# A change to a kernel

A Trainium2 kernel in Tile for eight cores. Each change is traced through the code before it is run; then its result is given, and at the end why.

## The inputs

From the reference program:

~~~python
D_MODEL = 1024
BATCH = 1
SEQ = 512
DEPTH = 1
CHUNK = 64
HEAD_DIM = 64
A_HEADS = 8
A_LEFT_CHUNKS = 8
A_BAND = (A_LEFT_CHUNKS + 1) * CHUNK
A_MAX_REL = 128
B_Q_HEADS = 8
B_KV_HEADS = 2
B_GROUP = B_Q_HEADS // B_KV_HEADS
B_WINDOW = 128
B_BAND_CHUNKS = B_WINDOW // CHUNK
B_BAND = B_BAND_CHUNKS * CHUNK
D_A = A_HEADS * HEAD_DIM
D_BQ = B_Q_HEADS * HEAD_DIM
D_BKV = B_KV_HEADS * HEAD_DIM
N_BRANCH = 2
D_IN = 3 * D_A + D_BQ + 2 * D_BKV + N_BRANCH * D_MODEL
D_FF = ((8 * D_MODEL // 3 + 255) // 256) * 256
ROPE_THETA = 10000.0
RMS_EPS = 1e-6
FFN_RES = 0.5
NEG_INF = -1e30
kernel_name = "hybrid_chunked_relbias_swa_sink_macaron"
_drawn_inputs = setup_float32
def setup_float32(seed: int = 0) -> dict:
    key = jax.random.key(0)
    ks = jax.random.split(key, 16)
    f32 = jnp.float32
    def w(k, shape, fan_in):
        return jax.random.normal(k, shape, f32) * (fan_in ** -0.5)
    def gain(k):
        return 1.0 + 0.02 * jax.random.normal(k, (DEPTH, D_MODEL), f32)
    return {
        "x": jax.random.normal(ks[0], (BATCH, SEQ, D_MODEL), f32),
        "g_ffn1": gain(ks[1]),
        "w_ffn1_gu": w(ks[2], (DEPTH, D_MODEL, 2 * D_FF), D_MODEL),
        "w_ffn1_down": w(ks[3], (DEPTH, D_FF, D_MODEL), D_FF),
        "g_mix": gain(ks[4]),
        "w_in": w(ks[5], (DEPTH, D_MODEL, D_IN), D_MODEL),
        "a_rel_bias": 0.5 * jax.random.normal(ks[6], (DEPTH, A_HEADS, 2 * A_MAX_REL + 1), f32),
        "b_sinks": jax.random.normal(ks[7], (DEPTH, B_Q_HEADS), f32),
        "w_branch_a": w(ks[8], (DEPTH, D_A, D_MODEL), D_A),
        "w_branch_b": w(ks[9], (DEPTH, D_BQ, D_MODEL), D_BQ),
        "w_out": w(ks[10], (DEPTH, D_MODEL, D_MODEL), D_MODEL),
        "g_ffn2": gain(ks[11]),
        "w_ffn2_gu": w(ks[12], (DEPTH, D_MODEL, 2 * D_FF), D_MODEL),
        "w_ffn2_down": w(ks[13], (DEPTH, D_FF, D_MODEL), D_FF),
        "g_final": 1.0 + 0.02 * jax.random.normal(ks[14], (D_MODEL,), f32),
    }
def setup_float32(seed=0):
    import zlib
    import numpy as np
    out = dict(_drawn_inputs(seed))
    spreads = {}
    factors = {'g_ffn1': 6.101, 'g_mix': 8.0, 'b_sinks': 8.0, 'g_ffn2': 7.181, 'g_final': 2.873}
    for name, (base, spread) in spreads.items():
        noise = np.random.default_rng([zlib.crc32(name.encode()), seed]).standard_normal(out[name].shape)
        drawn = base * np.exp(spread * noise) if base else spread * noise
        out[name] = __import__('jax').numpy.asarray(drawn.astype(out[name].dtype))
    for name, factor in factors.items():
        out[name] = (out[name] * factor).astype(out[name].dtype)
    return out
def setup_inputs():
    return {k: jnp.asarray(v).astype(jnp.bfloat16) for k, v in setup_float32(0).items()}
~~~

## The kernel

This version passes the check below.

~~~python
import numpy as np
import concourse.bass as bass
import concourse.tile as tile
from concourse import mybir
BF = mybir.dt.bfloat16
F16 = mybir.dt.float16
F32 = mybir.dt.float32
I32 = mybir.dt.int32
AF = mybir.ActivationFunctionType
AL = mybir.AluOpType
GROUPS = [list(range(8))]
CORES = ("core_a", "core_b", "hbm")
D, S, HB = 1024, 512, 256
FF, FC = 2816, 352
NEG = -1e30
RSQRT_MAGIC = 1597463007.0
PS_SCALE = 1.0 / 16.0
def input_shard_spec():
    return {
        "w_ffn1_down": (None, CORES, None),
        "w_ffn2_down": (None, CORES, None),
        "a_rel_bias": (None, CORES, None),
        "b_sinks": (None, CORES),
        "w_branch_a": (None, None, CORES),
        "w_branch_b": (None, None, CORES),
        "w_out": (None, CORES, None),
    }
TP, TC, TS, TE = 0, 64, 64 + 512, 64 + 1024
def _tables():
    t = np.zeros((128, TE + 32), np.float32)
    for i in range(32):
        t[64 + i + 32, TP + i] = -1.0
        t[64 + i, TP + i + 32] = 1.0
    inv = 10000.0 ** (-np.arange(32, dtype=np.float32) / 32)
    ang = np.arange(512, dtype=np.float32)[None, :] * inv[:, None].astype(np.float32)
    t[64:96, TC:TC + 512] = np.cos(ang)
    t[96:128, TC:TC + 512] = np.cos(ang)
    t[64:96, TS:TS + 512] = np.sin(ang)
    t[96:128, TS:TS + 512] = np.sin(ang)
    for p in range(128):
        t[p, TE + p % 32] = 1.0
    return t.astype(np.float16)
def kernel(tc, ins, outs):
    nc = tc.nc
    out = outs[0]
    x = ins["x"]
    tab_d = nc.inline_tensor(_tables(), name="const_tables")
    with (
        tc.sbuf_pool(name="cst", bufs=1) as cst,
        tc.sbuf_pool(name="big", bufs=1) as big,
        tc.sbuf_pool(name="wk", bufs=2) as wk,
        tc.psum_pool(name="ps", bufs=8) as ps,
        tc.tile_pool(name="dr", bufs=1, space=bass.MemoryType.DRAM) as dr,
    ):
        pid = nc.sync.partition_id()
        def bank(shape=(128, 512), dt=F32):
            return ps.tile(list(shape), dt, name="bk", tag="bk")
        P2 = range(2)
        a2a_src = [[[big.tile([128, 8, 4, 32], F16, name=f"as{s}{h}{p}") for p in P2] for h in P2] for s in range(3)]
        a2a_dst = [[[big.tile([128, 8, 128], F16, name=f"ad{s}{h}{p}") for p in P2] for h in P2] for s in range(3)]
        ag_src = [[[cst.tile([128, 4, 32], F16, name=f"gs{s}{h}{p}") for p in P2] for h in P2] for s in range(2)]
        ag_dst = [[[big.tile([128, 8, 128], F16, name=f"gd{s}{h}{p}") for p in P2] for h in P2] for s in range(2)]
        r_src = [[cst.tile([128, 32], F32, name=f"rs{s}{h}") for h in P2] for s in range(2)]
        r_dst = [[big.tile([128, 8, 32], F32, name=f"rd{s}{h}") for h in P2] for s in range(2)]
        o_src = [cst.tile([128, 256], F16, name=f"os{h}") for h in P2]
        o_dst = [big.tile([128, 8, 256], F16, name=f"od{h}") for h in P2]
        y_src = [cst.tile([128, 256], BF, name=f"ys{h}") for h in P2]
        y_dst = [big.tile([128, 8, 256], BF, name=f"yd{h}") for h in P2]
        shared = [t[:] for g in (a2a_dst + ag_dst) for l in g for t in l] + [t[:] for g in (r_dst + [o_dst, y_dst]) for t in g]
        with tc.collective(replica_groups=GROUPS, shared_outs=shared, sems=30) as cc, tc.manual_schedule():
            sem_i = [0]
            def exch(dst, src, **kw):
                sem = cc.sems[sem_i[0]]
                sem_i[0] += 1
                inc = cc.remote_dma_broadcast_einops(dst, src, remote_sem=sem, **kw)
                cc.wait_inc(sem, inc, acquire=[dst])
            nc.scalar.preload_act_table(AF.Silu)
            gl1 = cst.tile([8, 128], BF, name="gl1")
            gl = cst.tile([24, 128], BF, name="gl")
            sinkb = cst.tile([128, 1], BF, name="sinkb")
            x_sb = [big.tile([128, D], BF, name=f"x{t}") for t in range(4)]
            xr = x[0].rearrange("(t p) d -> p t d", p=128)
            nc.scalar.dma_start(out=gl1[:], in_=ins["g_ffn1"][0].rearrange("(k p) -> k p", p=128))
            nc.scalar.dma_start(out=x_sb[0][:], in_=xr[:, 0, :])
            nc.scalar.dma_start(out=x_sb[1][:], in_=xr[:, 1, :])
            def hold(dma, inst):
                tc.add_manual_dep(dma.ins, inst.ins.name, mybir.DependencyInfo(mybir.DependencyClass.Sync, mybir.DependencyReason.DATA), reason="pace")
            class GU:
                def __init__(self, w, tiles):
                    self.v = w[0].rearrange("(k p) (e f) -> p k e f", p=128, e=2)
                    self.t = tiles
                def load(self, c, after=None):
                    for e in P2:
                        d = nc.sync.dma_start(out=self.t[c][:, :, e, :], in_=self.v[:, 2 * c:2 * c + 2, e, bass.ds(pid * FC, FC)])
                        if after is not None:
                            hold(d, after)
                def w(self, k, e, j, n):
                    return self.t[k // 2][:, k % 2, e, j * 128:j * 128 + n]
            wdn_t = big.tile([128, 3, D], BF, name="wdn")
            def load_dn(w, after=None):
                wt = wdn_t
                for d in (
                    nc.sync.dma_start(out=wt[:, 0:2, :], in_=w[0, 0:256, :].rearrange("(k p) n -> p k n", p=128)),
                    nc.sync.dma_start(out=wt[0:96, 2, :], in_=w[0, 256:352, :]),
                ):
                    if after is not None:
                        hold(d, after)
                return wt
            wgu_t = [big.tile([128, 2, 2, FC], BF, name=f"wgu{c}") for c in range(4)]
            w1 = GU(ins["w_ffn1_gu"], wgu_t)
            w2 = GU(ins["w_ffn2_gu"], wgu_t)
            w1.load(0)
            w1.load(1)
            w1.load(2)
            w1.load(3)
            for t in (2, 3):
                nc.sync.dma_start(out=x_sb[t][:], in_=xr[:, t, :])
            wd1 = load_dn(ins["w_ffn1_down"])
            xo = cst.tile([64, D], BF, name="xo")
            xv = x[0].rearrange("(h r i) d -> h r i d", h=2, r=8)
            for h in P2:
                nc.sync.dma_start(out=xo[h * 32:(h + 1) * 32, :], in_=xv[h, bass.ds(pid, 1), :, :])
            for i, nm in enumerate(("g_mix", "g_ffn2")):
                nc.sync.dma_start(out=gl[i * 8:(i + 1) * 8, :], in_=ins[nm][0].rearrange("(k p) -> k p", p=128))
            nc.sync.dma_start(out=gl[16:24, :], in_=ins["g_final"].rearrange("(k p) -> k p", p=128))
            nc.sync.dma_start(out=sinkb[:], in_=ins["b_sinks"][0:1, 0:1].to_broadcast([128, 1]))
            win = [big.tile([128, 8, 128], BF, name=f"win{i}") for i in range(5)]
            wv = ins["w_in"][0].rearrange("(k p) n -> p k n", p=128)
            kvh = pid // 4
            def load_win(i, after=None):
                pieces = {
                    0: ((0, 64, pid * 64), (64, 64, pid * 64 + 1536)),
                    1: ((0, 64, pid * 64 + 512), (64, 64, kvh * 64 + 2048)),
                    2: ((0, 64, pid * 64 + 1024), (64, 64, kvh * 64 + 2176)),
                    3: ((0, 128, pid * 128 + 2304),),
                    4: ((0, 128, pid * 128 + 3328),),
                }[i]
                for off, n, src in pieces:
                    d = nc.sync.dma_start(out=win[i][:, :, off:off + n], in_=wv[:, :, bass.ds(src, n)])
                    if after is not None:
                        hold(d, after)
            load_win(0)
            tab = cst.tile([128, TE + 32], F16, name="tab")
            nc.sync.dma_start(out=tab[:], in_=tab_d[:, :])
            perm = tab[64:128, TP:TP + 64]
            sel = tab[:, TE:TE + 32]
            cos, sin = tab[64:128, TC:TC + 512], tab[64:128, TS:TS + 512]
            rb = ins["a_rel_bias"]
            rext = dr.tile([1, 640], BF, name="rext")
            r0 = rb[0, 0:1, 256:257]
            rx = lambda a, ap: bass.AP(rext[:].tensor, rext[0:1, a:a + 1].offset, ap)
            nc.sync.dma_start(out=rext[:, 0:256], in_=rb[0, 0:1, 1:257])
            nc.sync.dma_start(out=rx(256, [[1, 384], [1, 1]]), in_=bass.AP(r0.tensor, r0.offset, [[0, 384], [1, 1]]))
            btr = cst.tile([128, 512], BF, name="btr")
            identb = cst.tile([128, 128], BF, name="identb")
            ident = cst.tile([128, 128], F16, name="ident")
            identf = cst.tile([128, 128], F32, name="identf")
            ones = cst.tile([128, 128], BF, name="ones")
            onesf = cst.tile([128, 128], F32, name="onesf")
            nc.gpsimd.memset(ones[:], 1.0)
            nc.gpsimd.affine_select(out=identb[:], in_=ones[:], compare_op=AL.is_equal, fill=0.0, base=0, pattern=[[-1, 128]], channel_multiplier=1)
            warm = cst.tile([128, 512], BF, name="warm")
            nc.vector.memset(warm[:], 0.0)
            nc.vector.memset(onesf[:], 1.0)
            nc.vector.tensor_copy(out=ident[:], in_=identb[:])
            nc.vector.tensor_copy(out=identf[:], in_=identb[:])
            maskb = cst.tile([128, 256], BF, name="maskb")
            nc.vector.memset(maskb[:], 0.0)
            nc.vector.memset(maskb[:, 0:64], NEG)
            nc.vector.memset(maskb[64:128, 64:128], NEG)
            nc.vector.memset(maskb[0:64, 192:256], NEG)
            def keep_warm(n):
                t = bank()
                for _ in range(n):
                    nc.tensor.matmul(t[:], warm[:, 0:128], warm[:], start=True, stop=True)
            keep_warm(8)
            gt1 = cst.tile([128, 8], F32, name="gt1")
            gt = cst.tile([128, 24], F32, name="gt")
            def gcol(i, p):
                return gt[:, (i - 1) * 8 + 4 * p:(i - 1) * 8 + 4 * p + 4].unsqueeze(2).to_broadcast([128, 4, 32])
            def rsqrt_steps(y_ap, ss_ap, shape):
                xm = wk.tile(shape, F32, name="xm")
                y = wk.tile(shape, F32, name="ry")
                a = wk.tile(shape, F32, name="ra")
                v = nc.vector
                al = 64.0 / 9.0
                return [
                    lambda: v.tensor_scalar(out=xm[:], in0=ss_ap, scalar1=al / D, scalar2=al * 1e-6, op0=AL.mult, op1=AL.add),
                    lambda: v.tensor_scalar(out=y[:].bitcast(I32), in0=xm[:].bitcast(I32), scalar1=-0.5, scalar2=RSQRT_MAGIC, op0=AL.mult, op1=AL.add),
                    lambda: v.tensor_tensor(out=a[:], in0=y[:], in1=y[:], op=AL.mult),
                    lambda: v.tensor_tensor(out=xm[:], in0=a[:], in1=xm[:], op=AL.mult),
                    lambda: v.scalar_tensor_tensor(out=a[:], in0=xm[:], scalar=-10.0 / 3.0, in1=xm[:], op0=AL.add, op1=AL.mult),
                    lambda: v.scalar_tensor_tensor(out=y_ap, in0=a[:], scalar=5.0, in1=y[:], op0=AL.add, op1=AL.mult),
                ]
            def run(*fs):
                r = None
                for f in fs:
                    r = f()
                return r
            xT = [big.tile([128, 8, HB], F16, name=f"xT{h}") for h in P2]
            Rx = [big.tile([128, HB], F32, name=f"Rx{h}") for h in P2]
            def x_transpose(h, c):
                tp = bank((128, 4, 256), BF)
                for j in range(4):
                    for t in P2:
                        k = 4 * c + j
                        nc.tensor.transpose(tp[:, j, t * 128:(t + 1) * 128], x_sb[2 * h + t][:, k * 128:(k + 1) * 128], identb[:])
                def ev(j):
                    k = 4 * c + j
                    if c == 0:
                        nc.vector.tensor_scalar(out=xT[h][:, k, :], in0=tp[:, j, :], scalar1=gt1[:, k:k + 1], scalar2=None, op0=AL.mult)
                    else:
                        nc.scalar.activation(xT[h][:, k, :], tp[:, j, :], AF.Copy, scale=gt1[:, k:k + 1])
                return [lambda j=j: ev(j) for j in range(4)]
            def x_squares(h, t):
                if t == 0:
                    xss[h] = wk.tile([128, 2], F32, name="ssx")
                junk = wk.tile([128, D], BF, name="junk")
                nc.scalar.activation(junk[:], x_sb[2 * h + t][:], AF.Square, accum_out=xss[h][:, t:t + 1])
            xss = [None, None]
            def x_newton(h):
                rs = wk.tile([128, 2], F32, name="rsx")
                return rs, rsqrt_steps(rs[:], xss[h][:], [128, 2])
            def x_diag(rs):
                dg = wk.tile([128, 2, 128], F32, name="dgx")
                nc.vector.tensor_scalar(out=dg[:, 0, :], in0=identf[:], scalar1=rs[:, 0:1], scalar2=None, op0=AL.mult)
                nc.scalar.activation(dg[:, 1, :], identf[:], AF.Copy, scale=rs[:, 1:2])
                return dg
            def x_scale_bcast(h, dg):
                rp = bank()
                nc.tensor.matmul(rp[:, 0:256], onesf[:], dg[:].rearrange("p a b -> p (a b)"), start=True, stop=True)
                if h == 0:
                    nc.vector.tensor_copy(out=Rx[h][:], in_=rp[:, 0:256])
                else:
                    nc.scalar.copy(Rx[h][:], rp[:, 0:256])
            def ffn_mm(wgu, j, e, uT, ks, tile_=None):
                n = min(128, FC - j * 128)
                t = bank() if tile_ is None else tile_
                for k in ks:
                    nc.tensor.matmul(t[0:n, 0:HB], wgu.w(k, e, j, n), uT(k), start=k == 0, stop=k == 7)
                return t
            def act_tile():
                return [wk.tile([128, HB], F16, name=f"act{j}") for j in range(3)]
            def ffn_ev(g, u, j, R, act, sr_eng=None):
                n = min(128, FC - j * 128)
                gn = wk.tile([128, HB], F32, name="gn")
                sg = wk.tile([128, HB], F32, name="sg")
                sr = wk.tile([128, HB], F32, name="sr")
                def f_gn():
                    nc.vector.tensor_tensor(out=gn[0:n], in0=g[0:n, 0:HB], in1=R[0:n], op=AL.mult)
                    nc.scalar.activation(sg[0:n], gn[0:n], AF.Silu)
                def f_sr():
                    (sr_eng or nc.vector).tensor_tensor(out=sr[0:n], in0=sg[0:n], in1=R[0:n], op=AL.mult)
                def f_act():
                    return nc.vector.tensor_tensor(out=act[j][0:n], in0=u[0:n, 0:HB], in1=sr[0:n], op=AL.mult)
                return f_gn, f_sr, f_act
            def send_a2a(s, h, p):
                exch(a2a_dst[s][h][p][:], a2a_src[s][h][p][:].rearrange("p s k i -> p s (k i)"), rearrange="R p S f -> S p R f")
            def ffn_down(s, h, p, wdn, act, weave=(), hook=None):
                weave = list(weave)
                ts = [bank() for _ in range(4)]
                if p == 0:
                    order = [(kt, j) for kt in range(3) for j in range(4)]
                else:
                    order = [(kt, j) for j in range(4) for kt in range(3)]
                for i, (kt, j) in enumerate(order):
                    if i == 8 and hook is not None:
                        hook()
                    n = min(128, FC - kt * 128)
                    nc.tensor.matmul(ts[j][:, 0:HB], wdn[0:n, kt, (4 * p + j) * 128:(4 * p + j + 1) * 128], act[kt][0:n], start=kt == 0, stop=kt == 2)
                src = a2a_src[s][h][p]
                for j in range(4):
                    o, i = src[:, :, j, :], ts[j][:, 0:HB].rearrange("p (s i) -> p s i", s=8)
                    if j % 2:
                        for _ in range(3):
                            if weave:
                                weave.pop(0)()
                        last = nc.vector.tensor_scalar(out=o, in0=i, scalar1=PS_SCALE, scalar2=None, op0=AL.mult)
                    else:
                        nc.scalar.activation(o, i, AF.Copy, scale=PS_SCALE)
                run(*weave)
                send_a2a(s, h, p)
                return last
            hT = [[cst.tile([128, 4, 32], F32, name=f"hT{h}{p}") for p in P2] for h in P2]
            sqs = {}
            def tree(s, h, p, pe=False):
                res = 0.5 if s == 1 else 0.5 / PS_SCALE
                r = a2a_dst[s][h][p]
                hf = hT[h][p][:].rearrange("p k i -> p (k i)")
                v = nc.vector
                if pe:
                    t3 = bank()
                    for k in range(8):
                        nc.tensor.matmul(t3[:, 0:128], ident[:], r[:, k, :], start=k == 0, stop=k == 7)
                    steps = []
                else:
                    t1 = wk.tile([128, 4, 128], F16, name="t1")
                    t2 = wk.tile([128, 2, 128], F16, name="t2")
                    t3 = wk.tile([128, 128], F32, name="t3")
                    steps = [
                        lambda: v.tensor_tensor(out=t1[:], in0=r[:, 0:4, :], in1=r[:, 4:8, :], op=AL.add),
                        lambda: v.tensor_tensor(out=t2[:], in0=t1[:, 0:2, :], in1=t1[:, 2:4, :], op=AL.add),
                        lambda: v.tensor_tensor(out=t3[:], in0=t2[:, 0, :], in1=t2[:, 1, :], op=AL.add),
                    ]
                sq = wk.tile([128, 4, 32], BF, name=f"sq{p}")
                sqs[(s, h, p)] = sq
                def f_h():
                    i = v.scalar_tensor_tensor(out=hf, in0=t3[:, 0:128], scalar=res, in1=hf, op0=AL.mult, op1=AL.add)
                    nc.scalar.activation(sq[:].rearrange("p k i -> p (k i)"), hf, AF.Square)
                    return i
                def f_ag():
                    i = v.tensor_tensor(out=ag_src[s][h][p][:], in0=hT[h][p][:], in1=gcol(s + 1, p), op=AL.mult)
                    exch(ag_dst[s][h][p][:], ag_src[s][h][p][:].rearrange("p k i -> p (k i)"), repeat="R p f -> S p R f")
                    return i
                steps.append(f_h)
                if s < 2:
                    steps.append(f_ag)
                return steps
            def sums(s, h):
                ss = bank()
                for k in range(8):
                    nc.tensor.matmul(ss[:, 0:32], ones[:], sqs[(s, h, k // 4)][:, k % 4, :], start=k == 0, stop=k == 7)
                return ss
            def newton(s, h, ss):
                st = rsqrt_steps(r_src[s][h][:], ss[:, 0:32], [128, 32])
                def f_send():
                    i = st[-1]()
                    exch(r_dst[s][h][:], r_src[s][h][:], repeat="R p f -> S p R f")
                    return i
                return st[:-1] + [f_send]
            def R_of(s, h):
                return r_dst[s][h][:].rearrange("p r i -> p (r i)")
            def gathered(s, h):
                return lambda k: ag_dst[s][h][k // 4][:, :, (k % 4) * 32:(k % 4 + 1) * 32]
            QK = [big.tile([128, 2, HB], F16, name=f"QK{h}") for h in P2]
            QKB = [big.tile([128, 2, HB], F16, name=f"QKB{h}") for h in P2]
            V = [big.tile([128, 2, 128], F16, name=f"V{h}") for h in P2]
            gate = [[None, None], [None, None]]
            def w_mm(h, i, t=None, ks=range(8)):
                t = bank() if t is None else t
                u = gathered(0, h)
                for k in ks:
                    nc.tensor.matmul(t[:, 0:HB], win[i][:, k, :], u(k), start=k == 0, stop=k == 7)
                return t
            def qk_ev(h, q, k):
                return [
                    (lambda i=i, t=t: nc.vector.tensor_tensor(out=QK[h][:, i, :], in0=t[:, 0:HB], in1=R_of(0, h), op=AL.mult))
                    for i, t in ((0, q), (1, k))
                ]
            def rope_mul(h):
                hs = slice(h * HB, (h + 1) * HB)
                qc = wk.tile([128, 2, HB], F16, name="qc")
                qs = wk.tile([128, 2, HB], F16, name="qs")
                nc.vector.tensor_tensor(out=qc[64:128], in0=QK[h][64:128], in1=cos[:, hs].unsqueeze(1).to_broadcast([64, 2, HB]), op=AL.mult)
                nc.vector.tensor_tensor(out=qs[64:128], in0=QK[h][64:128], in1=sin[:, hs].unsqueeze(1).to_broadcast([64, 2, HB]), op=AL.mult)
                return qc, qs
            def rope_mm(h, qc, qs):
                t = bank()
                nc.tensor.matmul(t[64:128, :], ident[64:128, 64:128], qc[64:128].rearrange("p a b -> p (a b)"), start=True, stop=False)
                nc.tensor.matmul(t[64:128, :], perm, qs[64:128].rearrange("p a b -> p (a b)"), start=False, stop=True)
                nc.scalar.copy(QKB[h][64:128].rearrange("p a b -> p (a b)"), t[64:128, :])
            def v_ev(h, t):
                vts = wk.tile([128, HB], F16, name="vts")
                nc.vector.tensor_tensor(out=vts[:], in0=t[:, 0:HB], in1=R_of(0, h), op=AL.mult)
                return vts
            def v_tr(h, vts):
                vp = bank((128, 2, 128), F16)
                for j in P2:
                    nc.tensor.transpose(vp[:, j, :], vts[:, j * 128:(j + 1) * 128], ident[:])
                nc.scalar.copy(V[h][:], vp[:])
            def gate_ev(h, e, t):
                gn = wk.tile([128, HB], F32, name="gn")
                gt_t = cst.tile([128, HB], F16, name=f"gate{h}{e}")
                nc.vector.tensor_tensor(out=gn[:], in0=t[:, 0:HB], in1=R_of(0, h), op=AL.mult)
                nc.scalar.activation(gt_t[:], gn[:], AF.Tanh, scale=0.5)
                gate[h][e] = gt_t
            nsink = cst.tile([128, 1], F32, name="nsink")
            bt = cst.tile([128, 512], BF, name="bt")
            sbB = [cst.tile([128, 257], F32, name=f"sbB{t}") for t in range(4)]
            def attn_consts():
                nc.vector.tensor_scalar(out=nsink[:], in0=sinkb[:], scalar1=-1.0, scalar2=None, op0=AL.mult)
                for t in range(4):
                    n = 128 if t == 0 else 256
                    nc.vector.tensor_copy(out=sbB[t][:, n:n + 1], in_=nsink[:])
                bl = btr[:, 511:512]
                nc.vector.tensor_scalar(out=bt[:], in0=bass.AP(bl.tensor, bl.offset, [list(bl.ap[0]), [-1, 512]]), scalar1=8.0, scalar2=None, op0=AL.mult)
                nc.vector.memset(bt[0:64, 448:512], NEG)
            class Unit:
                def __init__(self, t, br):
                    self.t, self.br, self.h = t, br, t // 2
                    self.k0 = 0 if br == 0 else max(0, t - 1)
                    self.nk = t + 1 - self.k0
                    self.n = self.nk * 128
                def s(self):
                    src = QK if self.br == 0 else QKB
                    pr = slice(self.br * 64, self.br * 64 + 64)
                    self.sp = bank()
                    qs = slice((self.t % 2) * 128, (self.t % 2) * 128 + 128)
                    kt = self.k0
                    while kt <= self.t:
                        hh = kt // 2
                        ke = min(self.t + 1, 2 * hh + 2)
                        nc.tensor.matmul(self.sp[:, (kt - self.k0) * 128:(ke - self.k0) * 128], src[self.h][pr, 0, qs], src[hh][pr, 1, (kt % 2) * 128:(kt % 2) * 128 + (ke - kt) * 128], start=True, stop=True)
                        kt = ke
                def mx(self):
                    n = self.n
                    self.nm = wk.tile([128, 1], F32, name=f"nm{self.br}")
                    if self.br == 0:
                        self.sb = wk.tile([128, 512], F32, name="sb")
                        b_ap = bt[:, 512 - n:512]
                    else:
                        self.sb = sbB[self.t]
                        b_ap = maskb[:, 256 - n:256]
                    nc.vector.tensor_tensor_reduce(out=self.sb[:, 0:n], in0=self.sp[:, 0:n], in1=b_ap, scale=-0.125, scalar=(3e38 if self.br == 0 else nsink[:]), op0=AL.add, op1=AL.min, accum_out=self.nm[:])
                def ex(self):
                    n = self.n + self.br
                    self.p = wk.tile([128, 513], F16, name=f"p{self.br}")
                    self.sm = wk.tile([128, 1], F32, name=f"sm{self.br}")
                    return nc.scalar.activation(self.p[:, 0:n], self.sb[:, 0:n], AF.Exp, bias=self.nm[:], scale=-1.0, accum_out=self.sm[:])
                def nr(self):
                    rc = wk.tile([128, 1], F32, name=f"rc{self.br}")
                    self.pn = wk.tile([128, 512], F16, name=f"pn{self.br}")
                    nc.vector.reciprocal(out=rc[:], in_=self.sm[:])
                    nc.vector.tensor_scalar(out=self.pn[:, 0:self.n], in0=self.p[:, 0:self.n], scalar1=rc[:], scalar2=None, op0=AL.mult)
                def tr(self, eng):
                    pt = bank((128, 4, 128), F16)
                    for j in range(self.nk):
                        nc.tensor.transpose(pt[:, j, :], self.pn[:, j * 128:(j + 1) * 128], ident[:])
                    self.pts = wk.tile([128, 4, 128], F16, name=f"pts{self.br}")
                    if eng is nc.scalar:
                        eng.copy(self.pts[:, 0:self.nk, :], pt[:, 0:self.nk, :])
                    else:
                        eng.tensor_copy(out=self.pts[:, 0:self.nk, :], in_=pt[:, 0:self.nk, :])
                def pv(self, o):
                    pr = slice(self.br * 64, self.br * 64 + 64)
                    tl = self.t % 2
                    for j in range(self.nk):
                        kt = self.k0 + j
                        nc.tensor.matmul(o[pr, tl * 128:(tl + 1) * 128], V[kt // 2][:, kt % 2, self.br * 64:self.br * 64 + 64], self.pts[:, j, :], start=j == 0, stop=j == self.nk - 1)
            def attn_out(h, o):
                i = nc.scalar.copy(o_src[h][:], o[:, 0:HB])
                exch(o_dst[h][:], o_src[h][:], repeat="R p f -> S p R f")
                return i
            def branch_mm(h, mid=None):
                g = o_dst[h]
                ya, yb = bank(), bank()
                for r in range(8):
                    if r == 4 and mid is not None:
                        mid()
                    nc.tensor.matmul(ya[:, 0:HB], wbr[0:64, r, :], g[0:64, r, :], start=r == 0, stop=r == 7)
                    nc.tensor.matmul(yb[:, 0:HB], wbr[64:128, r, :], g[64:128, r, :], start=r == 0, stop=r == 7)
                ma = wk.tile([128, HB], F16, name="ma")
                mb = wk.tile([128, HB], F16, name="mb")
                mg = wk.tile([128, HB], F16, name="mg")
                return mg, [
                    lambda: nc.vector.scalar_tensor_tensor(out=ma[:], in0=gate[h][0][:], scalar=1.0, in1=ya[:, 0:HB], op0=AL.add, op1=AL.mult),
                    lambda: nc.vector.scalar_tensor_tensor(out=mb[:], in0=gate[h][1][:], scalar=1.0, in1=yb[:, 0:HB], op0=AL.add, op1=AL.mult),
                    lambda: nc.vector.tensor_tensor(out=mg[:], in0=ma[:], in1=mb[:], op=AL.add),
                ]
            def w_out(h, mg):
                tiles = []
                for q in range(4):
                    t = bank((128, 2, HB))
                    for j in P2:
                        nc.tensor.matmul(t[:, j, :], wo[:, (2 * q + j) * 128:(2 * q + j + 1) * 128], mg[:], start=True, stop=True)
                    tiles.append(t)
                done = []
                def ev():
                    p = len(done)
                    src = a2a_src[1][h][p]
                    for q in P2:
                        o = src[:, :, 2 * q:2 * q + 2, :].rearrange("p s j i -> p j s i")
                        i = tiles[2 * p + q][:].rearrange("p j (s i) -> p j s i", s=8)
                        if q:
                            last = nc.vector.tensor_copy(out=o, in_=i)
                        else:
                            nc.scalar.copy(o, i)
                    send_a2a(1, h, p)
                    done.append(last)
                    return last
                return ev
            epst = cst.tile([128, 1], F32, name="epst")
            def final_hg(h, p):
                hg = wk.tile([128, 4, 32], F16, name=f"hgf{p}")
                nc.vector.tensor_tensor(out=hg[:], in0=hT[h][p][:], in1=gcol(3, p), op=AL.mult)
                return hg
            def final_t(tp, p, hg):
                for kk in range(4):
                    k = 4 * p + kk
                    q = k // 2
                    nc.tensor.transpose(tp[32 * q:32 * q + 32, (k % 2) * 128:(k % 2) * 128 + 128], hg[:, kk, :], ident[:], tile_position=(0, 32 * q))
            def final_ss(ss):
                junk = wk.tile([128, 32], F32, name="junk2")
                ssc = wk.tile([128, 1], F32, name="ssc")
                nc.vector.tensor_tensor_reduce(out=junk[:], in0=ss[:, 0:32], in1=sel, scale=1.0, scalar=0.0, op0=AL.mult, op1=AL.add, accum_out=ssc[:])
                return ssc
            def final_r(ss):
                ssc = final_ss(ss)
                rs = wk.tile([128, 1], F32, name="rsf")
                sd = wk.tile([128, 1], F32, name="sd")
                nc.scalar.activation(sd[:], ssc[:], AF.Sqrt, scale=1.0 / D, bias=epst[:])
                nc.vector.reciprocal(out=rs[:], in_=sd[:])
                return rs
            def final_o(h, tp, rs):
                nc.vector.tensor_scalar(out=y_src[h][:], in0=tp[:], scalar1=rs[:], scalar2=None, op0=AL.mult)
            def final_send(h):
                for p in P2:
                    pr = slice(64 * p, 64 * p + 64)
                    exch(y_dst[h][pr], y_src[h][pr], repeat="R p f -> S p R f")
            def store(h, after=None):
                for q in range(4):
                    d = (nc.scalar if q % 2 else nc.sync).dma_start(out=out[0, h * HB:(h + 1) * HB, q * 256:(q + 1) * 256].rearrange("(r p) d -> p r d", p=32), in_=y_dst[h][32 * q:32 * q + 32])
                    if after is not None:
                        hold(d, after)
            xh = [(lambda k: xT[0][:, k, :]), (lambda k: xT[1][:, k, :])]
            gt_ps = bank((128, 8), BF)
            nc.tensor.transpose(gt_ps[:], gl1[:], identb[0:8, 0:8])
            nc.vector.tensor_copy(out=gt1[:], in_=gt_ps[:])
            x_squares(0, 0)
            x_squares(0, 1)
            for ev in x_transpose(0, 0):
                ev()
            for ev in x_transpose(0, 1):
                ev()
            rs0, st = x_newton(0)
            run(*st)
            dg = x_diag(rs0)
            gu = [[bank(), bank()], [bank(), bank()]]
            for c in range(4):
                if c == 3:
                    x_scale_bcast(0, dg)
                for j in P2:
                    for e in P2:
                        ffn_mm(w1, j, e, xh[0], (2 * c, 2 * c + 1), gu[j][e])
            act = act_tile()
            g = ffn_mm(w1, 2, 0, xh[0], range(8))
            u = ffn_mm(w1, 2, 1, xh[0], range(8))
            x_squares(1, 0)
            gn0, sr0, ac0 = ffn_ev(gu[0][0], gu[0][1], 0, Rx[0], act)
            gn1, sr1, ac1 = ffn_ev(gu[1][0], gu[1][1], 1, Rx[0], act, nc.gpsimd)
            gn2, sr2, ac2 = ffn_ev(g, u, 2, Rx[0], act)
            run(gn0, gn1, sr0, sr1, ac0, gn2, ac1, sr2, ac2)
            x_squares(1, 1)
            for ev in x_transpose(1, 0) + x_transpose(1, 1):
                ev()
            rs1, st = x_newton(1)
            l0 = ffn_down(0, 0, 0, wd1, act, st)
            dg1 = x_diag(rs1)
            load_win(1, l0)
            nc.sync.dma_start(out=btr[:], in_=rx(0, [[1, 128], [1, 512]]))
            gt_ps = bank((128, 24), BF)
            nc.tensor.transpose(gt_ps[:], gl[:], identb[0:24, 0:24])
            xop = bank((128, 8, 64), BF)
            for k in range(8):
                nc.tensor.transpose(xop[:, k, :], xo[:, k * 128:(k + 1) * 128], identb[0:64, 0:64])
            nc.vector.tensor_copy(out=gt[:], in_=gt_ps[:])
            l1 = ffn_down(0, 0, 1, wd1, act)
            x_scale_bcast(1, dg1)
            for h in P2:
                for p in P2:
                    nc.vector.tensor_copy(out=hT[h][p][:], in_=xop[:, 4 * p:4 * p + 4, h * 32:(h + 1) * 32])
            load_win(2, l1)
            def gu(wgu, j, uT, R, act, mid=None):
                g = ffn_mm(wgu, j, 0, uT, range(8))
                r = mid() if mid is not None else None
                u = ffn_mm(wgu, j, 1, uT, range(8))
                return ffn_ev(g, u, j, R, act) + ((r,) if mid is not None else ())
            act = act_tile()
            gn, sr, ac = gu(w1, 0, xh[1], Rx[1], act)
            t = tree(0, 0, 0)
            run(t[0], gn, t[1], t[2], sr, t[3], t[4], ac)
            attn_consts()
            nc.vector.memset(epst[:], 1e-6)
            gn, sr, ac = gu(w1, 1, xh[1], Rx[1], act)
            t = tree(0, 0, 1)
            run(t[0], gn, t[1], t[2], sr, t[3])
            hold_a = t[4]()
            ac()
            gn, sr, ac = gu(w1, 2, xh[1], Rx[1], act)
            n = newton(0, 0, sums(0, 0))
            gn()
            nc.scalar.preload_act_table(AF.Exp)
            run(*n[0:3], sr, *n[3:5], ac)
            n[5]()
            load_win(3, hold_a)
            q = w_mm(0, 0, None, range(4))
            k = w_mm(0, 1, None, range(4))
            load_win(4, ffn_down(0, 1, 0, wd1, act))
            w_mm(0, 0, q, range(4, 8))
            w_mm(0, 1, k, range(4, 8))
            run(*qk_ev(0, q, k))
            qc, qs = rope_mul(0)
            i = ffn_down(0, 1, 1, wd1, act)
            wbr = big.tile([128, 8, 128], BF, name="wbr")
            wo = big.tile([128, D], BF, name="wo")
            hold(nc.sync.dma_start(out=wbr[0:64, :, :], in_=ins["w_branch_a"][0].rearrange("(r k) n -> k r n", k=64)), i)
            nc.sync.dma_start(out=wbr[64:128, :, :], in_=ins["w_branch_b"][0].rearrange("(r k) n -> k r n", k=64))
            A = [Unit(t, 0) for t in range(4)]
            B = [Unit(t, 1) for t in range(4)]
            A[0].s()
            A[1].s()
            rope_mm(0, qc, qs)
            A[0].mx()
            A[0].ex()
            A[1].mx()
            A[1].ex()
            run(*tree(0, 1, 0, True))
            A[0].nr()
            B[0].s()
            B[1].s()
            B[0].mx()
            B[0].ex()
            B[1].mx()
            B[1].ex()
            A[1].nr()
            v = w_mm(0, 2)
            vts = v_ev(0, v)
            i = run(*tree(0, 1, 1, True))
            w2.load(0, i)
            A[0].tr(nc.scalar)
            A[1].tr(nc.scalar)
            v_tr(0, vts)
            B[0].nr()
            B[1].nr()
            ga = w_mm(0, 3)
            B[0].tr(nc.vector)
            B[1].tr(nc.scalar)
            ss = sums(0, 1)
            o = bank()
            for un in (A[0], A[1], B[0], B[1]):
                un.pv(o)
            i = attn_out(0, o)
            hold(nc.sync.dma_start(out=wo[:], in_=ins["w_out"][0]), i)
            w2.load(1)
            w2.load(2)
            wd2 = load_dn(ins["w_ffn2_down"])
            run(*newton(0, 1, ss))
            gate_ev(0, 0, ga)
            q1 = w_mm(1, 0)
            k1 = w_mm(1, 1)
            gb = w_mm(0, 4)
            run(*qk_ev(1, q1, k1))
            qc, qs = rope_mul(1)
            gate_ev(0, 1, gb)
            mg, ops = branch_mm(0)
            A[2].s()
            A[3].s()
            rope_mm(1, qc, qs)
            run(*ops)
            A[2].mx()
            w0 = w_out(0, mg)
            w0()
            A[2].ex()
            w2.load(3, w0())
            A[3].mx()
            A[3].ex()
            B[2].s()
            B[3].s()
            v1 = w_mm(1, 2)
            B[2].mx()
            B[2].ex()
            B[3].mx()
            B[3].ex()
            A[2].nr()
            A[3].nr()
            ga = w_mm(1, 3)
            run(*tree(1, 0, 0, True))
            A[2].tr(nc.scalar)
            A[3].tr(nc.scalar)
            B[2].nr()
            B[3].nr()
            t1 = tree(1, 0, 1, True)
            vts = v_ev(1, v1)
            run(*t1)
            v_tr(1, vts)
            B[2].tr(nc.vector)
            B[3].tr(nc.vector)
            ss = sums(1, 0)
            o = bank()
            for un in (A[2], A[3], B[2], B[3]):
                un.pv(o)
            gb = w_mm(1, 4)
            run(*newton(1, 0, ss))
            attn_out(1, o)
            nc.scalar.preload_act_table(AF.Silu)
            gate_ev(1, 0, ga)
            gate_ev(1, 1, gb)
            act = act_tile()
            uT, R = gathered(1, 0), R_of(1, 0)
            gn, sr, ac = gu(w2, 0, uT, R, act)
            run(gn, sr, ac)
            box = []
            gn, sr, ac, _ = gu(w2, 1, uT, R, act, lambda: box.append(branch_mm(1)))
            mg, ops = box[0]
            gn()
            run(*ops)
            w1o = w_out(1, mg)
            run(sr, ac)
            w1o()
            w1o()
            gn, sr, ac = gu(w2, 2, uT, R, act)
            run(gn, sr, ac)
            ffn_down(2, 0, 0, wd2, act, (), lambda: run(*tree(1, 1, 0, True), *tree(1, 1, 1, True)))
            n = newton(1, 1, sums(1, 1))
            ffn_down(2, 0, 1, wd2, act, n)
            act = act_tile()
            uT, R = gathered(1, 1), R_of(1, 1)
            gn, sr, ac = gu(w2, 0, uT, R, act)
            t = tree(2, 0, 0)
            run(gn, t[0], t[1], sr, t[2], ac, t[3])
            hg = [final_hg(0, 0)]
            gn, sr, ac = gu(w2, 1, uT, R, act)
            t = tree(2, 0, 1)
            run(gn, t[0], t[1], sr, t[2], ac, t[3])
            hg.append(final_hg(0, 1))
            gn, sr, ac = gu(w2, 2, uT, R, act)
            ss = sums(2, 0)
            tp = bank((128, 256), F16)
            for p in P2:
                final_t(tp, p, hg[p])
            run(gn, sr, ac)
            ssc = final_ss(ss)
            rs = wk.tile([128, 1], F32, name="rsf0")
            ffn_down(2, 1, 0, wd2, act, rsqrt_steps(rs[:], ssc[:], [128, 1]))
            final_o(0, tp, rs)
            ffn_down(2, 1, 1, wd2, act)
            nc.scalar.preload_act_table(AF.Sqrt)
            final_send(0)
            keep_warm(5)
            i0 = run(*tree(2, 1, 0, True))
            store(0, i0)
            hg0 = final_hg(1, 0)
            tp = bank((128, 256), F16)
            t1 = tree(2, 1, 1, True)
            final_t(tp, 0, hg0)
            run(*t1)
            ss = sums(2, 1)
            hg1 = final_hg(1, 1)
            final_t(tp, 1, hg1)
            rs = final_r(ss)
            final_o(1, tp, rs)
            final_send(1)
            store(1)
~~~

## The check

Each version is built for the chip and then run in the instruction-level simulator with its race detector on. The run must end, and the outputs must be finite and agree with the reference within bounds. A version can fail by a data race, a semaphore race, a deadlock, NaN or inf, wrong values, a read of memory that it has not written, or a refusal by the build. The simulator fills memory that was never written with NaN and refuses most reads of bytes that still belong to an earlier tile. Tile gives a tile its slot at its first write; tiles of one tag take their slots in the order in which the code first writes them, while other ready work may be reordered; a deadlock over slots is found when the kernel is built.

## Change 1, to the kernel above

~~~diff
--- before.py
+++ after.py
@@ -417,10 +417,14 @@
                     self.p = wk.tile([128, 513], F16, name=f"p{self.br}")
                     self.sm = wk.tile([128, 1], F32, name=f"sm{self.br}")
                     return nc.scalar.activation(self.p[:, 0:n], self.sb[:, 0:n], AF.Exp, bias=self.nm[:], scale=-1.0, accum_out=self.sm[:])
-                def nr(self):
+                def nr(self, mid=None, pre=None):
+                    if pre is not None:
+                        pre()
                     rc = wk.tile([128, 1], F32, name=f"rc{self.br}")
                     self.pn = wk.tile([128, 512], F16, name=f"pn{self.br}")
                     nc.vector.reciprocal(out=rc[:], in_=self.sm[:])
+                    if mid is not None:
+                        mid()
                     nc.vector.tensor_scalar(out=self.pn[:, 0:self.n], in0=self.p[:, 0:self.n], scalar1=rc[:], scalar2=None, op0=AL.mult)
                 def tr(self, eng):
                     pt = bank((128, 4, 128), F16)
@@ -509,7 +513,7 @@
                     exch(y_dst[h][pr], y_src[h][pr], repeat="R p f -> S p R f")
             def store(h, after=None):
                 for q in range(4):
-                    d = (nc.scalar if q % 2 else nc.sync).dma_start(out=out[0, h * HB:(h + 1) * HB, q * 256:(q + 1) * 256].rearrange("(r p) d -> p r d", p=32), in_=y_dst[h][32 * q:32 * q + 32])
+                    d = (nc.scalar if h and q % 2 else nc.sync).dma_start(out=out[0, h * HB:(h + 1) * HB, q * 256:(q + 1) * 256].rearrange("(r p) d -> p r d", p=32), in_=y_dst[h][32 * q:32 * q + 32])
                     if after is not None:
                         hold(d, after)
             xh = [(lambda k: xT[0][:, k, :]), (lambda k: xT[1][:, k, :])]
@@ -620,12 +624,14 @@
             A[0].tr(nc.scalar)
             A[1].tr(nc.scalar)
             v_tr(0, vts)
-            B[0].nr()
-            B[1].nr()
+            nt = newton(0, 1, sums(0, 1))
+            B[0].nr(nt[0], nt[1])
+            run(nt[2])
+            B[1].nr(nt[3], nt[4])
             ga = w_mm(0, 3)
+            run(nt[5])
             B[0].tr(nc.vector)
             B[1].tr(nc.scalar)
-            ss = sums(0, 1)
             o = bank()
             for un in (A[0], A[1], B[0], B[1]):
                 un.pv(o)
@@ -634,14 +640,13 @@
             w2.load(1)
             w2.load(2)
             wd2 = load_dn(ins["w_ffn2_down"])
-            run(*newton(0, 1, ss))
             gate_ev(0, 0, ga)
             q1 = w_mm(1, 0)
             k1 = w_mm(1, 1)
             gb = w_mm(0, 4)
             run(*qk_ev(1, q1, k1))
+            gate_ev(0, 1, gb)
             qc, qs = rope_mul(1)
-            gate_ev(0, 1, gb)
             mg, ops = branch_mm(0)
             A[2].s()
             A[3].s()
@@ -663,16 +668,16 @@
             B[3].ex()
             A[2].nr()
             A[3].nr()
-            ga = w_mm(1, 3)
+            ga = w_mm(1, 3, None, range(4))
             run(*tree(1, 0, 0, True))
+            w_mm(1, 3, ga, range(4, 8))
+            run(*tree(1, 0, 1, True))
             A[2].tr(nc.scalar)
             A[3].tr(nc.scalar)
+            vts = v_ev(1, v1)
+            v_tr(1, vts)
             B[2].nr()
             B[3].nr()
-            t1 = tree(1, 0, 1, True)
-            vts = v_ev(1, v1)
-            run(*t1)
-            v_tr(1, vts)
             B[2].tr(nc.vector)
             B[3].tr(nc.vector)
             ss = sums(1, 0)
@@ -713,17 +718,20 @@
             t = tree(2, 0, 1)
             run(gn, t[0], t[1], sr, t[2], ac, t[3])
             hg.append(final_hg(0, 1))
-            gn, sr, ac = gu(w2, 2, uT, R, act)
-            ss = sums(2, 0)
+            box = []
+            gn, sr, ac, ss = gu(w2, 2, uT, R, act, lambda: sums(2, 0))
             tp = bank((128, 256), F16)
             for p in P2:
                 final_t(tp, p, hg[p])
-            run(gn, sr, ac)
+            rs = wk.tile([128, 1], F32, name="rsf0")
+            gn()
             ssc = final_ss(ss)
-            rs = wk.tile([128, 1], F32, name="rsf0")
-            ffn_down(2, 1, 0, wd2, act, rsqrt_steps(rs[:], ssc[:], [128, 1]))
+            st = rsqrt_steps(rs[:], ssc[:], [128, 1])
+            run(st[0], st[1], sr, st[2], st[3], ac)
+            ffn_down(2, 1, 0, wd2, act)
+            run(st[4], st[5])
+            ffn_down(2, 1, 1, wd2, act)
             final_o(0, tp, rs)
-            ffn_down(2, 1, 1, wd2, act)
             nc.scalar.preload_act_table(AF.Sqrt)
             final_send(0)
             keep_warm(5)
~~~

### Trace

1. The diff, hunk by hunk.
 - `Unit.nr` gains `mid=None, pre=None`, in that order. `pre()` runs before `reciprocal`, `mid()` between `reciprocal` and the scaling. Tags `rc0/1` and `pn0/1` are unchanged.
 - `store`: for h=0 all four q go to `nc.sync`; for h=1 q=1,3 stay on `nc.scalar`.
 - First attention half: `sums(0, 1)` moves before `B[0].nr`. The six `newton(0,1)` steps spread over `B[0].nr`, `B[1].nr` and after `ga = w_mm(0, 3)`. Touched: one `bk` bank; tags `xm`, `ry`, `ra`; `r_src[0][1]`; one semaphore.
 - `run(*newton(0, 1, ss))` is removed; `gate_ev(0,1,gb)` goes ahead of `rope_mul(1)`.
 - Second half: `w_mm(1,3)` is split 0-3 and 4-7 around tree (1,0,0); tree (1,0,1), `v_ev` and `v_tr` move up.
 - Tail: `sums(2,0)` becomes the `mid` of `gu`; the rsqrt steps interleave; `final_o(0,...)` moves after the second `ffn_down`.

2. The `nr` signature and its callers. The definition is `def nr(self, mid=None, pre=None)`. The calls `A[0].nr()` and `A[2].nr()` pass nothing, so both tests skip. The changed calls are positional: `B[0].nr(nt[0], nt[1])` and `B[1].nr(nt[3], nt[4])`. Question: which step lands in which slot? The first positional argument binds to `mid`, the second to `pre`. So B[0] has mid=nt[0], pre=nt[1], and B[1] has mid=nt[3], pre=nt[4].

3. What the steps are. `newton` returns `st[:-1] + [f_send]`, so nt[0..4] are rsqrt steps 0..4 and nt[5] is the last step plus the exchange:
 - nt[0]: `out=xm[:], in0=ss_ap` — the only first write of xm.
 - nt[1]: `out=y[:].bitcast(I32), in0=xm[:].bitcast(I32)` — reads xm.
 - nt[2]: a = y*y.
 - nt[3]: xm = a*xm.
 - nt[4]: a = (xm - 10/3)*xm.
 - nt[5]: `r_src` = (a + 5)*y, then the send.

4. The order by hand. B[0].nr: `pre()` is nt[1], which reads xm; then `reciprocal`; then `mid()` is nt[0], which writes xm; then the scaling. `run(nt[2])`. B[1].nr: `pre()` is nt[4], then reciprocal, then nt[3], then scaling. After `ga`, nt[5]. The executed sequence is 1, 0, 2, 4, 3, 5 instead of 0, 1, 2, 3, 4, 5.

5. Does anybody write this xm before nt[1] reads it? `xm = wk.tile(shape, F32, name="xm")` is made anew in each call of `rsqrt_steps`, so this one belongs to newton(0,1) alone. Earlier writers of the tag are the tiles of `x_newton(0)`, `x_newton(1)` and `newton(0, 0, ...)`. Those are other tiles in the two slots, and their bytes are not this tile's. The tile gets its slot at its first write, which is nt[0], traced after nt[1]. No dependency can put nt[0] first, since a read traced before a write gives at most an order of read before write. So the Vector instruction of nt[1] reads a tile with no written bytes; whatever lies beneath is unwritten memory or an earlier xm. This is the failure.

6. Would the values survive if the read were let through? y would come from stale or NaN data, not from `ss` of half 1. In addition nt[4] before nt[3] makes a = (x - 10/3)*x from the scaled sum rather than from y²x, and nt[5] uses that. `r_src[0][1]` would be wrong, and `qk_ev(1, ...)`, `v_ev(1, ...)` and the gates of half 1 multiply by it. This fault is real too, but it is met after the read.

7. Inputs of the moved `sums(0,1)`. It reads `sqs[(0,1,0)]` and `sqs[(0,1,1)]`, whose Square activations are created in `run(*tree(0, 1, 0, True))` and `i = run(*tree(0, 1, 1, True))`, both earlier. That closes.

8. Semaphores. Exchange calls: a2a 12, ag 8, r 4, o 2, y 4, total 30 against `sems=30`. The diff moves r(0,1) before o(0) in the counter, identically on every core, and each exchange still has its own semaphore. No sharing arises.

9. Banks in the first half. First writes in order: pt of A[0], pt of A[1], vp, ss, ga, pt of B[0], pt of B[1], o: eight. The first three are evacuated by the scalar copies before. ss is read by nt[0], issued before the B transposes; ga waits for `gate_ev(0,0,ga)`. At most ga stays across, so no slot cycle appears before `q1`.

10. Moves in the middle. `gate_ev(0,1,gb)` reads gb and `R_of(0,0)`; swapping it with `rope_mul(1)` shares no tile with it. In the split `w_mm(1,3, ga, range(4, 8))` the start is at k=0 and the stop at k=7, one group in one bank; tree (1,0,0) writes its own t3 in another slot. By the Trainium skill's PSUM page a `first_mm` clears the bits of its own 2 KiB bank only, so the open group in ga keeps its partial sum. `vts` is written by `v_ev(1, v1)` before `v_tr(1, vts)`, and V[1] is written before `pv`. These close.

11. Tail. `gu(..., lambda: sums(2, 0))` returns four values, unpacked into `gn, sr, ac, ss`: right count. st[0..5] run in order: 0, 1, sr, 2, 3, ac, then 4, 5 after the first `ffn_down`. `rs` is written by st[5] before `final_o(0, tp, rs)`. tp holds one bank through two `ffn_down`s: 1 + 4 + 4 = 9 tiles, with the ninth taking a bank evacuated by the first call's copies, which do not wait on tp. `box = []` is unused. `final_send(0)` still follows `final_o(0)`.

12. `store(0, i0)`: the four DMAs on sync are held on `i0`, and the tile framework orders them after the acquire of `y_dst[0]`. Only the queue changes. Both are HWDGE issuers, legal for a plain copy.

13. Ranking. The argument swap is certain on every schedule: xm is read at nt[1] with its sole first write, nt[0], behind it. The wrong arithmetic of step 6 is downstream. No deadlock, race or space problem was found elsewhere. How the builder treats a tile read before it has a slot is not shown, so a refusal is a lesser possibility, and NaN a lesser one still. The forecast is a read of unwritten or foreign bytes.

Verdict before the run: it reads memory that it has not written, or goes out of bounds (chance of passing: 2 in 100).

### Result

The version read memory that it had not written, or went out of bounds.

~~~text
concourse.bass_interp.WorkerFailure: Worker process crashed during simulation: 1 (exit code 1), 3 (exit code 1), 4 (exit code 1)
Worker 1 raised RuntimeError: Attempt to read data for sbuf tensor xm_820 (id: 190) accessed memory that's potentially conflicting with
- xm_428 (line 182, id: 136)
(The other workers' errors are in this exception's `raised`, and on stderr.)
~~~

## Trying a fix

Step 5 found this fault: `xm_820` is the `xm` of `newton(0, 1, ...)`, read by `nt[1]` before `nt[0]` writes it, while its bytes still belong to the earlier `xm_428`. Declaring `pre` before `mid` in `nr` corrects both positional calls, including the reversed `nt[3]` and `nt[4]`.

~~~diff
--- before.py
+++ after.py
@@ -418,5 +418,5 @@
                     self.sm = wk.tile([128, 1], F32, name=f"sm{self.br}")
                     return nc.scalar.activation(self.p[:, 0:n], self.sb[:, 0:n], AF.Exp, bias=self.nm[:], scale=-1.0, accum_out=self.sm[:])
-                def nr(self, mid=None, pre=None):
+                def nr(self, pre=None, mid=None):
                     if pre is not None:
                         pre()
~~~

The steps now run 0, 1, 2, 3, 4, 5, so `xm` is written before its first read and `a` gets the intended arithmetic. Calls without arguments are untouched. No tile, bank or semaphore is added. The first fault could have hidden one in the reordered second half or the tail. That risk looks small. Chance of passing: 93 in 100.

The patched version passed the check.

The run confirms that calling `pre` with `nt[0]` and `nt[3]` cures the fault in both calls, and that no second fault stops this version; it was not run on a chip. The patch adds no order and gives up no part of the change. Swapping the arguments at the two `B` calls would mend it too. No run tested the other hunks alone; they passed together.

## Why change 1 failed

The deciding rule comes from the stated check: most reads of bytes that were never written, or that still belong to an earlier tile, are refused, as the Vector instruction's read of `xm` was here. Before the change, `run(*newton(0, 1, ss))` called the steps in list order, so `xm` was written before it was read.

A chip would be harmed (not run): the code computes `y` from stale bytes and `a` from the scaled sum, so `r_src[0][1]` is wrong, and it multiplies half 1's q, k, v and gates.

The trace in hindsight. The forecast was right, for the right cause. Steps 2 to 5 decided it: the positional binding, the sequence 1, 0, 2, 4, 3, 5, and the read of `xm` before its only first write. The 30 exchanges (12, 8, 4, 2, 4) recount.

On step 5's alternative, worker 1's message names an earlier `xm` as the possible owner of the bytes. It also settles step 13's doubt about a refusal, since the build went through. The patched version's pass bears out the conclusion of steps 9 and 11 that the banks cause no deadlock. The second fault, in step 6, `nt[4]` before `nt[3]`, is gone there: the same one-line edit cures it.

To carry over. When a chain of dependent steps is handed to a function through positional callback parameters, bind each argument to its parameter name and write out the order in which the body calls them, then check that each step's reads come after the writes whose values they need. A tile's first write must precede its first read, and a later rewrite must come before the step that uses its value, as `nt[3]` before `nt[4]`.
